# Layer-0 value projection and input packing, bias-table loads, and the attention/retention interleave of the two-layer hybrid decoder

A Trainium2 kernel in Tile, reviewed for correctness before it was run.

## The reference

~~~python
import math
import jax, jax.numpy as jnp
from jax import lax
import numpy as np
D_MODEL = 1024
BATCH = 1
SEQ = 256
DEPTH = 2
HEAD_DIM = 64
N_MIX_HEADS = D_MODEL // HEAD_DIM
CONV_WIDTH = D_MODEL // 4
CONV_GROUPS = CONV_WIDTH // HEAD_DIM
RET_HEADS = (N_MIX_HEADS - CONV_GROUPS) // 2
MOBA_HEADS = N_MIX_HEADS - CONV_GROUPS - RET_HEADS
RET_WIDTH = RET_HEADS * HEAD_DIM
MOBA_WIDTH = MOBA_HEADS * HEAD_DIM
IN_COLS = 4 * RET_WIDTH + 3 * MOBA_WIDTH + 3 * CONV_WIDTH
CONV_K = 3
RET_CHUNK = 128
MOBA_BLOCK = 256
MOBA_TOPK = 3
MOBA_Q_CHUNK = 16
REL_BUCKETS = 32
REL_MAX_DIST = 128
ROPE_BASE = 10000.0
D_FF = 256 * ((8 * D_MODEL // 3 + 255) // 256)
DN_ALPHA = (2.0 * DEPTH) ** 0.25
DN_BETA = (8.0 * DEPTH) ** -0.25
LN_EPS = 1e-5
kernel_name = "hybrid_retention_moba_shortconv_deepnorm"
F32 = jnp.float32
def layer_norm(x, g, b):
    xf = x.astype(F32)
    mu = jnp.mean(xf, axis=-1, keepdims=True)
    var = jnp.mean(jnp.square(xf - mu), axis=-1, keepdims=True)
    y = (xf - mu) * lax.rsqrt(var + LN_EPS)
    return (y * g.astype(F32) + b.astype(F32)).astype(x.dtype)
def causal_dwconv(x, w):
    K = w.shape[0]
    S = x.shape[1]
    xp = jnp.pad(x, ((0, 0), (K - 1, 0), (0, 0)))
    y = xp[:, 0:S] * w[0]
    for i in range(1, K):
        y = y + xp[:, i:i + S] * w[i]
    return y
def split_heads(t, n_heads):
    B, S, _ = t.shape
    return t.reshape(B, S, n_heads, HEAD_DIM).transpose(0, 2, 1, 3)
def merge_heads(t):
    B, H, S, dh = t.shape
    return t.transpose(0, 2, 1, 3).reshape(B, S, H * dh)
def rotary(t):
    S, dh = t.shape[2], t.shape[3]
    inv = ROPE_BASE ** (-jnp.arange(0, dh, 2, dtype=F32) / dh)
    ang = jnp.arange(S, dtype=F32)[:, None] * inv[None, :]
    cos, sin = jnp.cos(ang), jnp.sin(ang)
    t1, t2 = t[..., : dh // 2], t[..., dh // 2:]
    return jnp.concatenate([t1 * cos - t2 * sin, t1 * sin + t2 * cos], axis=-1)
def retention(q, k, v):
    B, H, S, dh = q.shape
    C = RET_CHUNK
    n = S // C
    log_g = jnp.log(1.0 - 2.0 ** (-5.0 - jnp.arange(H, dtype=F32)))
    idx = jnp.arange(C, dtype=F32)
    diff = idx[:, None] - idx[None, :]
    decay = jnp.where(diff >= 0, jnp.exp(jnp.maximum(diff, 0.0)[None] * log_g[:, None, None]), 0.0)
    xi = jnp.exp((idx + 1.0)[None, :] * log_g[:, None])
    zeta = jnp.exp((C - 1.0 - idx)[None, :] * log_g[:, None])
    g_chunk = jnp.exp(C * log_g)
    def to_chunks(t):
        return t.reshape(B, H, n, C, dh).transpose(2, 0, 1, 3, 4)
    def step(state, qkv):
        qc, kc, vc = qkv
        scores = jnp.einsum('bhcd,bhed->bhce', qc, kc) * decay[None]
        inner = jnp.einsum('bhce,bhev->bhcv', scores, vc)
        cross = jnp.einsum('bhcd,bhdv->bhcv', qc, state) * xi[None, :, :, None]
        state = state * g_chunk[None, :, None, None] + jnp.einsum(
            'bhcd,bhcv->bhdv', kc * zeta[None, :, :, None], vc)
        return state, inner + cross
    state0 = jnp.zeros((B, H, dh, dh), F32)
    _, out = lax.scan(step, state0, (to_chunks(q), to_chunks(k), to_chunks(v)))
    return out.transpose(1, 2, 0, 3, 4).reshape(B, H, S, dh)
def t5_bucket(dist):
    n = jnp.maximum(dist, 0)
    max_exact = REL_BUCKETS // 2
    nf = jnp.maximum(n, 1).astype(F32)
    large = max_exact + (jnp.log(nf / max_exact) / math.log(REL_MAX_DIST / max_exact)
                         * (REL_BUCKETS - max_exact)).astype(jnp.int32)
    large = jnp.minimum(large, REL_BUCKETS - 1)
    return jnp.where(n < max_exact, n, large)
def moba_attention(q, k, v, rel_bias):
    B, H, S, dh = q.shape
    L = MOBA_BLOCK
    nb = -(-S // L)
    pad = nb * L - S
    kp = jnp.pad(k, ((0, 0), (0, 0), (0, pad), (0, 0))).reshape(B, H, nb, L, dh)
    vp = jnp.pad(v, ((0, 0), (0, 0), (0, pad), (0, 0))).reshape(B, H, nb, L, dh)
    k_mean = jnp.mean(kp, axis=3)
    topk = min(MOBA_TOPK, nb)
    scale = dh ** -0.5
    rel_t = rel_bias.T.astype(F32)
    bi = jnp.arange(B)[:, None, None, None]
    hi = jnp.arange(H)[None, :, None, None]
    Qc = MOBA_Q_CHUNK
    nc = S // Qc
    q_chunks = q.reshape(B, H, nc, Qc, dh).transpose(2, 0, 1, 3, 4)
    def attend(args):
        qi, ci = args
        q_pos = ci * Qc + jnp.arange(Qc, dtype=jnp.int32)
        own = (ci * Qc) // L
        gate = jnp.einsum('bhqd,bhnd->bhqn', qi, k_mean)
        gate = jnp.where(jnp.arange(nb) < own, gate, -jnp.inf)
        _, sel = lax.top_k(gate, topk)
        sel_valid = jnp.arange(topk) < own
        kg = kp[bi, hi, sel]
        vg = vp[bi, hi, sel]
        k_pos_sel = sel[..., None] * L + jnp.arange(L, dtype=jnp.int32)
        b_sel = rel_t[hi[..., None], t5_bucket(q_pos[:, None, None] - k_pos_sel)]
        s_sel = jnp.einsum('bhqd,bhqjld->bhqjl', qi, kg) * scale + b_sel
        s_sel = jnp.where(sel_valid[:, None], s_sel, -jnp.inf)
        k_own = lax.dynamic_index_in_dim(kp, own, axis=2, keepdims=False)
        v_own = lax.dynamic_index_in_dim(vp, own, axis=2, keepdims=False)
        k_pos_own = own * L + jnp.arange(L, dtype=jnp.int32)
        dist_own = q_pos[:, None] - k_pos_own[None, :]
        b_own = rel_t[:, t5_bucket(dist_own)]
        s_own = jnp.einsum('bhqd,bhld->bhql', qi, k_own) * scale + b_own[None]
        s_own = jnp.where(dist_own >= 0, s_own, -jnp.inf)
        logits = jnp.concatenate([s_sel.reshape(B, H, Qc, topk * L), s_own], axis=-1)
        p = jax.nn.softmax(logits, axis=-1)
        p_sel = p[..., : topk * L].reshape(B, H, Qc, topk, L)
        p_own = p[..., topk * L:]
        return (jnp.einsum('bhqjl,bhqjld->bhqd', p_sel, vg)
                + jnp.einsum('bhql,bhld->bhqd', p_own, v_own))
    out = lax.map(attend, (q_chunks, jnp.arange(nc, dtype=jnp.int32)))
    return out.transpose(1, 2, 0, 3, 4).reshape(B, H, S, dh)
def head_group_norm(t):
    mu = jnp.mean(t, axis=-1, keepdims=True)
    var = jnp.mean(jnp.square(t - mu), axis=-1, keepdims=True)
    return (t - mu) * lax.rsqrt(var + LN_EPS)
def hybrid_mixer(h, w_in, conv_w, w_out, rel_bias):
    proj = h @ w_in
    o = np.cumsum([0, RET_WIDTH, RET_WIDTH, RET_WIDTH, RET_WIDTH,
                   MOBA_WIDTH, MOBA_WIDTH, MOBA_WIDTH, CONV_WIDTH, CONV_WIDTH, CONV_WIDTH])
    parts = [proj[..., int(o[i]):int(o[i + 1])] for i in range(10)]
    rq, rk, rv, rg, mq, mk, mv, cb, cc, ch = parts
    scale = HEAD_DIM ** -0.5
    q_r = rotary(split_heads(rq, RET_HEADS).astype(F32))
    k_r = rotary(split_heads(rk, RET_HEADS).astype(F32)) * scale
    v_r = split_heads(rv, RET_HEADS).astype(F32)
    y_ret = merge_heads(head_group_norm(retention(q_r, k_r, v_r))) * jax.nn.silu(rg.astype(F32))
    y_moba = merge_heads(moba_attention(split_heads(mq, MOBA_HEADS).astype(F32),
                                        split_heads(mk, MOBA_HEADS).astype(F32),
                                        split_heads(mv, MOBA_HEADS).astype(F32), rel_bias))
    y_conv = cb.astype(F32) * causal_dwconv(cc.astype(F32) * ch.astype(F32), conv_w.astype(F32))
    cat = jnp.concatenate([y_ret, y_moba, y_conv], axis=-1).astype(h.dtype)
    return cat @ w_out
def conv_ffn(h, w_up, ffn_conv_w, w_down):
    u = h @ w_up
    a, b = u[..., :D_FF], u[..., D_FF:]
    a = causal_dwconv(a, ffn_conv_w)
    return (jax.nn.gelu(a.astype(F32), approximate=False) * b.astype(F32)).astype(h.dtype) @ w_down
def setup_inputs(seed: int = 0) -> dict:
    key = jax.random.key(seed)
    ks = jax.random.split(key, 12)
    nrm = jax.random.normal
    x = nrm(ks[0], (BATCH, SEQ, D_MODEL), F32)
    w_in = nrm(ks[1], (DEPTH, D_MODEL, IN_COLS), F32) * D_MODEL ** -0.5
    conv_w = nrm(ks[2], (DEPTH, CONV_K, CONV_WIDTH), F32) * CONV_K ** -0.5
    w_out = nrm(ks[3], (DEPTH, D_MODEL, D_MODEL), F32) * (D_MODEL ** -0.5 * DN_BETA)
    ln1_g = 1.0 + 0.02 * nrm(ks[4], (DEPTH, D_MODEL), F32)
    ln1_b = 0.02 * nrm(ks[5], (DEPTH, D_MODEL), F32)
    w_up = nrm(ks[6], (DEPTH, D_MODEL, 2 * D_FF), F32) * D_MODEL ** -0.5
    ffn_conv_w = nrm(ks[7], (DEPTH, CONV_K, D_FF), F32) * CONV_K ** -0.5
    w_down = nrm(ks[8], (DEPTH, D_FF, D_MODEL), F32) * (D_FF ** -0.5 * DN_BETA)
    ln2_g = 1.0 + 0.02 * nrm(ks[9], (DEPTH, D_MODEL), F32)
    ln2_b = 0.02 * nrm(ks[10], (DEPTH, D_MODEL), F32)
    rel_bias = 0.2 * nrm(ks[11], (REL_BUCKETS, MOBA_HEADS), F32)
    return {"x": x, "w_in": w_in, "conv_w": conv_w, "w_out": w_out,
            "ln1_g": ln1_g, "ln1_b": ln1_b, "w_up": w_up, "ffn_conv_w": ffn_conv_w,
            "w_down": w_down, "ln2_g": ln2_g, "ln2_b": ln2_b, "rel_bias": rel_bias}
def reference(x, w_in, conv_w, w_out, ln1_g, ln1_b, w_up, ffn_conv_w, w_down, ln2_g, ln2_b, rel_bias):
    for l in range(DEPTH):
        mix = hybrid_mixer(x, w_in[l], conv_w[l], w_out[l], rel_bias)
        x = layer_norm(DN_ALPHA * x + mix, ln1_g[l], ln1_b[l])
        f = conv_ffn(x, w_up[l], ffn_conv_w[l], w_down[l])
        x = layer_norm(DN_ALPHA * x + f, ln2_g[l], ln2_b[l])
    return x
_drawn_inputs = setup_inputs
def setup_inputs(seed=0):
    import zlib
    import numpy as np
    out = dict(_drawn_inputs(seed))
    spreads = {}
    factors = {'rel_bias': 5.178}
    for name, (base, spread) in spreads.items():
        noise = np.random.default_rng([zlib.crc32(name.encode()), seed]).standard_normal(out[name].shape)
        drawn = base * np.exp(spread * noise) if base else spread * noise
        out[name] = __import__('jax').numpy.asarray(drawn.astype(out[name].dtype))
    for name, factor in factors.items():
        out[name] = (out[name] * factor).astype(out[name].dtype)
    return out
~~~

## The kernel before

This version passed the check below.

~~~python
import math
from contextlib import ExitStack, nullcontext
import numpy as np
import concourse.bass as bass
import concourse.tile as tile
from concourse import mybir
from concourse._compat import with_exitstack
F32 = mybir.dt.float32
F32R = mybir.dt.float32r
AF = mybir.ActivationFunctionType
ALU = mybir.AluOpType
PSUM = bass.MemoryType.PSUM
P = 128
D = 1024
T = 256
NT = T // P
DEPTH = 2
HD = 64
NH = 6
HW = NH * HD
CW = 256
DFF = 2816
KD = D // P
NF = DFF // P
BUCKETS = 32
MAX_DIST = 128
ALPHA = (2.0 * DEPTH) ** 0.25
EPS = 1e-5
MASKED = -1e30
FBLK = ["mq0", "mq1", "mq2", "mk0", "mk1", "mk2", "rq0", "rk0", "rq1", "rk1", "rq2", "rk2",
        "ch0", "cc0", "cb0", "ch1", "cc1", "cb1"]
VG = 256
NV = 2 * HW // VG
WO_ORDER = (6, 7, 3, 4, 5, 0, 1, 2)
SLOTS = 6
LOOKAHEAD = 5
TAIL = 4
LAST = 5
GSTEP = 3
FILL = (2, 1, 1, 2)
AT = ((7, 8), (7, 8), (6, 8), (20, 22))
WARM = 6
WIDE = range(3, 18)
HALVES = (slice(0, HD), slice(HD, P))
@with_exitstack
def hybrid_decoder(ctx: ExitStack, tc: tile.TileContext, x, xT, wv, wf, wt, w_out, wg, w_up, w_down,
                   conv_w, ffn_w, ln1_g, ln1_b, ln2_g, ln2_b, rel_bias,
                   c_ident, c_rot, c_decay, c_bucket, out):
    nc = tc.nc
    cp = ctx.enter_context(tc.tile_pool(name="cp", bufs=1))
    wp = ctx.enter_context(tc.tile_pool(name="wp", bufs=1))
    xp = ctx.enter_context(tc.tile_pool(name="xp", bufs=1))
    ap = ctx.enter_context(tc.tile_pool(name="ap", bufs=1))
    sp = ctx.enter_context(tc.tile_pool(name="sp", bufs=4))
    pa = ctx.enter_context(tc.tile_pool(name="pa", bufs=4, space=PSUM))
    pb = ctx.enter_context(tc.tile_pool(name="pb", bufs=4, space=PSUM))
    dp = ctx.enter_context(tc.tile_pool(name="dp", bufs=1, space=bass.MemoryType.DRAM))
    def acc():
        return pa.tile([P, 512], F32, name="acc", tag="acc")
    def att():
        return pb.tile([P, 512], F32, name="att", tag="att")
    def big(dtype, name):
        return wp.tile([P, 1024], dtype, name=name, tag="big", bufs=2 * TAIL)
    def raw():
        return wp.tile([P, 1024], F32, name="raw", tag="raw", bufs=5)
    def tokens(t):
        return slice(t * P, t * P + P)
    def split(dst_hi, dst_lo, src):
        nc.scalar.copy(dst_hi, src)
        nc.vector.tensor_sub(dst_lo, src, dst_hi.bitcast(F32))
    units = []
    for l in range(DEPTH):
        def add(key, src, held=False):
            units.append(((l,) + key, src, held))
        if l == 0:
            for k in range(KD):
                add(("v", k), wv[l, :, k // 4, :, k % 4, :].rearrange("g p c -> p g c"))
        else:
            for g in range(NV):
                for i in range(2):
                    add(("v", g, i), wv[l, g, i])
        for n in FBLK:
            add((n,), wf[l, FBLK.index(n)])
        for i in range(4):
            add(("rg", i), wt[l, :, 2 * i:2 * i + 2, :])
        for n, k in enumerate(WO_ORDER):
            add(("wo", k), w_out[l, k], n >= KD - TAIL)
        for i in range(4):
            add(("g", i), wg[l, i])
        for f in range(2, NF):
            for i in range(2):
                add(("up", f, i), w_up[l, f, :, i])
            for d in ((0, 1) if f == 2 else (f - 1,)):
                add(("dn", d), w_down[l, d], d >= NF - TAIL)
        add(("dn", NF - 1), w_down[l, NF - 1], True)
    index = {u[0]: i for i, u in enumerate(units)}
    ready = {}
    state = {"next": 0}
    def convert(key, hi, lo, r, n):
        m = n // 2 if key[1] in ("up", "dn") and key[2] < 4 else n
        for c in range(0, n, m):
            split(hi[:, c:c + m], lo[:, c:c + m], r[:, c:c + m])
    def prepare(upto):
        while state["next"] < min(upto, len(units)):
            key, src, held = units[state["next"]]
            r = raw()
            if held:
                hi, lo = big(F32R, "hhi"), big(F32R, "hlo")
            else:
                hi = wp.tile([P, 1024], F32R, name="whi", tag="whi", bufs=SLOTS)
                lo = wp.tile([P, 1024], F32R, name="wlo", tag="wlo", bufs=SLOTS)
            if len(src.shape) == 2:
                nc.sync.dma_start(r, src)
                convert(key, hi, lo, r, 1024)
            elif state["next"] < KD:
                load_first(state["next"], r, src, hi, lo)
            else:
                k, c = src.shape[1:]
                nc.sync.dma_start(r[:, :k * c].rearrange("p (k c) -> p k c", k=k), src)
                convert(key, hi, lo, r, k * c)
            ready[key] = (hi, lo)
            state["next"] += 1
            if state["next"] >= 7 and spread:
                spread.pop(0)()
    def weights(*key, ahead=LOOKAHEAD):
        prepare(index[key] + 1 + ahead)
        return ready.pop(key)
    def parts():
        x = xp.tile([P, KD, 2, T], F32R, name="xx", tag="xx")
        return x, x[:, :, 0, :], x[:, :, 1, :]
    xx, xh, xl = parts()
    def load_first(k, r, src, hi, lo):
        if k % 4 == 0:
            state["x"] = raw().rearrange("p (k t) -> p k t", k=4)
        xr = state["x"][:, k % 4]
        nc.sync.dma_start(xr, xT[:, k])
        split(xh[:, k], xl[:, k], xr)
        for a, b in ((0, 1), (1, NV)) if k == 0 else ((0, NV),):
            c = slice(a * VG, b * VG)
            nc.sync.dma_start(r[:, c].rearrange("p (g c) -> p g c", c=VG), src[:, a:b])
            split(hi[:, c], lo[:, c], r[:, c])
    xtok = xp.tile([P, NT, D], F32, name="xtok", tag="xtok", bufs=2)
    rel = cp.tile([BUCKETS + 1, NH], F32, name="rel")
    ident = cp.tile([P, P], F32, name="ident")
    rot = cp.tile([P, 2, T], F32, name="rot")
    cw = cp.tile([P, DEPTH, 2, 3], F32, name="cw")
    fw = cp.tile([P, DEPTH, NF, 3], F32, name="fw")
    mhalf = cp.tile([P, 2 * NH], F32, name="mhalf")
    nc.vector.memset(mhalf, -0.5)
    def warm_up():
        zero = cp.tile([P, P], F32, name="zero")
        nc.vector.memset(zero, 0.0)
        ps = att()
        for i in range(WARM):
            nc.tensor.matmul(ps[:, :P], zero, zero, start=True, stop=True)
    bias = cp.tile([P, NH, T], F32, name="bias")
    decay = cp.tile([P, NH, T], F32, name="decay")
    scratch = dp.tile([NH, HW], F32, name="scratch")
    def load_rows():
        pr = att()
        nc.tensor.matmul(pr[:NH, :HW], rel, bucket[:BUCKETS + 1, :], start=True, stop=True)
        nc.vector.tensor_copy(row[:NH, :], pr[:NH, :HW])
        nc.sync.dma_start(scratch, row[:NH, :])
    def load_bias(i):
        sa = scratch[:]
        nc.sync.dma_start(bias[:, 2 * i:2 * i + 2, :],
                          bass.AP(tensor=sa.tensor, offset=sa.offset + 2 * i * HW, ap=[[1, P], [HW, 2], [1, T]]))
    def load(*pairs):
        for dst, src in pairs:
            nc.sync.dma_start(dst, src)
    bucket = ap.tile([P, HW], F32, name="bucket", tag="t384", bufs=6)
    row = ap.tile([P, HW], F32, name="row", tag="t384", bufs=6)
    nc.vector.memset(rel, MASKED)
    xr = x.rearrange("(t p) d -> p t d", p=P)
    spread = [lambda: load((rel[:BUCKETS, :], rel_bias), (bucket[:BUCKETS + 1, :], c_bucket)),
              lambda: load((ident, c_ident), (rot, c_rot)),
              load_rows,
              lambda: load((cw, conv_w), (fw, ffn_w))]
    spread += [lambda i=i: load_bias(i) for i in range(3)]
    spread += [lambda i=i: load((decay[:, 3 * i:3 * i + 3, :], c_decay[:, 3 * i:3 * i + 3, :])) for i in range(2)]
    spread += [lambda i=i: load((xtok[:, i // 2, i % 2 * 512:i % 2 * 512 + 512],
                                 xr[:, i // 2, i % 2 * 512:i % 2 * 512 + 512])) for i in range(4)]
    warm_up()
    prepare(5)
    def bcast(src):
        t = xp.tile([P, D], F32, name="lnp", tag="lnp", bufs=2)
        nc.sync.dma_start(t, bass.AP(tensor=src.tensor, offset=src.offset, ap=[[0, P], [1, D]]))
        return t
    def rsqrt(dst, src, n):
        v = sp.tile([P, 2 * NH], F32, name="veps", tag="veps")
        nc.vector.tensor_scalar_add(v[:, :n], src, EPS)
        nc.gpsimd.tensor_tensor(dst, v[:, :n], mhalf[:, :n], op=ALU.pow)
    def mirrored(src, n):
        return bass.AP(tensor=src.tensor, offset=src.offset + P - 1, ap=[list(src.ap[0]), [P, n], [-1, P]])
    def mm3(ps, lhi, llo, rhi, rlo, first, last):
        nc.tensor.matmul(ps, lhi, rhi, start=first, stop=False)
        nc.tensor.matmul(ps, llo, rhi, start=False, stop=False)
        nc.tensor.matmul(ps, lhi, rlo, start=False, stop=last)
    def layer_norm(t, ps, xin, g, b, xout, store=None):
        st = sp.tile([P, 2, 6], F32, name="st", tag="st")
        for h in range(2):
            s = slice(512 * h, 512 * h + 512)
            nc.vector.scalar_tensor_tensor(xout[:, t, s], xin[:, t, s], ALPHA, ps[h], op0=ALU.mult, op1=ALU.add)
            nc.vector.bn_stats(st[:, h, :], xout[:, t, s])
        mv = sp.tile([P, 2], F32, name="mv", tag="mv")
        nc.vector.bn_aggr(mv, st)
        rstd = sp.tile([P, 1], F32, name="rstd", tag="rstd")
        rsqrt(rstd, mv[:, 1:2], 1)
        done = None
        for h in range(2):
            s = slice(512 * h, 512 * h + 512)
            with tc.issue_after(done.ins) if done and not store else nullcontext():
                nc.vector.scalar_tensor_tensor(xout[:, t, s], xout[:, t, s], mv[:, 0:1], g[:, s],
                                               op0=ALU.subtract, op1=ALU.mult)
            n = 256 if store and h and t else 512
            for a in range(512 * h, 512 * h + 512, n):
                s = slice(a, a + n)
                done = nc.vector.scalar_tensor_tensor(xout[:, t, s], xout[:, t, s], rstd, b[:, s],
                                                      op0=ALU.mult, op1=ALU.add)
                if store:
                    store(s)
    def fetch_table(func, after):
        nc.scalar.activation(sp.tile([P, 1], F32, name="table", tag="table", bufs=1), after[:, :1], func)
    def transpose_split(t, src, hi, lo, n, k0):
        ps = att()
        pv = ps.rearrange("p (k q) -> p k q", k=4)
        for j in range(n):
            nc.tensor.transpose(pv[:, j, :], src[:, j * P:(j + 1) * P], ident)
        split(hi[:, k0:k0 + n, tokens(t)], lo[:, k0:k0 + n, tokens(t)], pv[:, :n, :])
    vt = [big(F32, "v") for _ in range(NT)]
    banks = [acc(), acc(), acc(), acc(), att(), att()]
    for k in range(KD):
        hi, lo = weights(0, "v", k)
        for g in range(NV):
            c = slice(g * VG, g * VG + VG)
            for t in range(NT):
                mm3(banks[2 * g + t][:, :VG], xh[:, k, tokens(t)], xl[:, k, tokens(t)], hi[:, c], lo[:, c],
                    k == 0, k == KD - 1)
    for g in range(NV):
        for t in range(NT):
            nc.scalar.copy(vt[t][:, g * VG:g * VG + VG], banks[2 * g + t][:, :VG])
    for l in range(DEPTH):
        def token_group(name):
            ps = [acc() for _ in range(NT)]
            for i in range(4):
                hi, lo = weights(l, name, i)
                for t in range(NT):
                    for j in range(2):
                        k = 2 * i + j
                        c = slice(j * HW, j * HW + HW)
                        mm3(ps[t][:, :HW], xh[:, k, tokens(t)], xl[:, k, tokens(t)], hi[:, c], lo[:, c],
                            k == 0, k == KD - 1)
            return ps
        def feature_block(*name):
            hi, lo = weights(l, *name)
            ps = acc()
            for k in range(KD):
                c = slice(k * P, k * P + P)
                nc.tensor.matmul(ps[:, :T], hi[:, c], xh[:, k, :], start=k == 0, stop=False)
                nc.tensor.matmul(ps[:, :T], hi[:, c], xl[:, k, :], start=False, stop=False)
                nc.tensor.matmul(ps[:, :T], lo[:, c], xh[:, k, :], start=False, stop=k == KD - 1)
            return ps
        ch = xp.tile([P, KD, T], F32R, name="cath", tag="cath")
        cl = xp.tile([P, KD, T], F32R, name="catl", tag="catl")
        mv = [v[:, :HW] for v in vt]
        rv = [v[:, HW:2 * HW] for v in vt]
        class Pair:
            def __init__(self):
                a, b = big(F32R, "pair"), ap.tile([P, T], F32, name="plain", tag="plain", bufs=4)
                self.narrow, self.wide = b[:, :P], b[:, P:]
                self.narrow_hi, self.narrow_lo = a[:, :P], a[:, P:2 * P]
                self.wide_hi, self.wide_lo = a[:, 2 * P:4 * P], a[:, 4 * P:6 * P]
            def scores(self, ps, c128, c256):
                for lhs, rhs, c, first, last in (
                        (self.narrow, self.wide, c128, True, True),
                        (self.narrow_hi, self.wide_hi, c256, True, False),
                        (self.narrow_lo, self.wide_hi, c256, False, False),
                        (self.narrow_hi, self.wide_lo, c256, False, True)):
                    for r, p in zip(HALVES, ps):
                        nc.tensor.matmul(p[:, c], lhs[r], rhs[r], start=first, stop=last)
        def buf256(name):
            return ap.tile([P, T], F32, name=name, tag="b256", bufs=3)
        moba = [Pair() for _ in range(3)]
        for i, m in enumerate(moba):
            p = feature_block(f"mq{i}")[:, :T]
            q = buf256("q")
            nc.scalar.mul(m.narrow[:, None, :], mirrored(p[:, :P], 1), HD ** -0.5)
            nc.scalar.mul(q[:, None, :P], mirrored(p[:, P:], 1), HD ** -0.5)
            split(m.narrow_hi, m.narrow_lo, q[:, :P])
        for i, m in enumerate(moba):
            p = feature_block(f"mk{i}")[:, :T]
            nc.scalar.copy(m.wide, p[:, :P])
            split(m.wide_hi, m.wide_lo, p)
        if l == 0:
            fetch_table(AF.Exp, ident)
        ret = [Pair() for _ in range(3)]
        turned = []
        def projections():
            for j, m in enumerate(ret):
                for name in ("rq", "rk"):
                    p = []
                    for step in block_in_halves((f"{name}{j}",), p):
                        yield
                    a, b = rotary(p[0])
                    y = buf256("y")
                    if name == "rq":
                        nc.vector.tensor_add(y, a, b)
                        nc.scalar.copy(m.wide, y[:, P:])
                        split(m.wide_hi, m.wide_lo, y)
                    else:
                        nc.vector.tensor_add(y[:, :P], a[:, :P], b[:, :P])
                        nc.vector.tensor_add(m.narrow, a[:, P:], b[:, P:])
                        split(m.narrow_hi, m.narrow_lo, y[:, :P])
                    yield
                turned.append(j)
            for i in range(2):
                for step in short_conv(i):
                    yield
        def rotary(p):
            sw, a = buf256("sw"), buf256("a")
            for c in range(0, P, 32):
                d = c + 32 if c % HD == 0 else c - 32
                nc.scalar.copy(sw[c:c + 32], p[d:d + 32])
            nc.vector.tensor_mul(sw, sw, rot[:, 1, :])
            nc.vector.tensor_mul(a, p, rot[:, 0, :])
            return a, sw
        def block_in_halves(key, result, ahead=LOOKAHEAD):
            hi, lo = weights(l, *key, ahead=ahead)
            ps = acc()
            for k in range(KD):
                c = slice(k * P, k * P + P)
                nc.tensor.matmul(ps[:, :T], hi[:, c], xh[:, k, :], start=k == 0, stop=False)
                nc.tensor.matmul(ps[:, :T], hi[:, c], xl[:, k, :], start=False, stop=False)
                nc.tensor.matmul(ps[:, :T], lo[:, c], xh[:, k, :], start=False, stop=k == KD - 1)
                if k == KD // 2 - 1:
                    yield
            result.append(ps[:, :T])
        def short_conv(i):
            p = []
            for step in block_in_halves((f"ch{i}",), p):
                yield
            hsb = sp.tile([P, T], F32, name="hsb", tag="f256", bufs=6)
            nc.scalar.copy(hsb, p[0])
            yield
            for step in block_in_halves((f"cc{i}",), p):
                yield
            pr_ = sp.tile([P, T], F32, name="prod", tag="f256", bufs=6)
            nc.vector.tensor_mul(pr_, p[1], hsb)
            z = sp.tile([P, T], F32, name="z", tag="f256", bufs=6)
            nc.vector.tensor_scalar_mul(z, pr_, cw[:, l, i, 2:3])
            nc.vector.scalar_tensor_tensor(z[:, 1:], pr_[:, :T - 1], cw[:, l, i, 1:2], z[:, 1:],
                                           op0=ALU.mult, op1=ALU.add)
            nc.vector.scalar_tensor_tensor(z[:, 2:], pr_[:, :T - 2], cw[:, l, i, 0:1], z[:, 2:],
                                           op0=ALU.mult, op1=ALU.add)
            yield
            for step in block_in_halves((f"cb{i}",), p):
                yield
            y = sp.tile([P, T], F32, name="yc", tag="f256", bufs=6)
            nc.vector.tensor_mul(y, p[2], z)
            split(ch[:, 6 + i, :], cl[:, 6 + i, :], y)
            yield
        bulk = projections()
        def fill(n):
            for _ in range(n):
                next(bulk, None)
        prob = {}
        def moba_scores(j):
            banks = [att(), att()]
            moba[j].scores(banks, slice(0, P), slice(P, 3 * P))
            for h, ps in zip((2 * j, 2 * j + 1), banks):
                m = sp.tile([P, 4], F32, name="sm", tag="sm")
                pr_ = prob[h] = ap.tile([P, HW], F32, name="prob", tag="t384", bufs=6)
                for t, s, bs in ((0, slice(0, P), slice(P, T)), (1, slice(P, 3 * P), slice(0, T))):
                    nc.vector.tensor_tensor_reduce(pr_[:, s], ps[:, s], bias[:, h, bs], -1.0, 3e38,
                                                   op0=ALU.add, op1=ALU.min, accum_out=m[:, t:t + 1])
                    nc.scalar.activation(pr_[:, s], pr_[:, s], AF.Exp, bias=m[:, t:t + 1], scale=-1.0,
                                         accum_out=m[:, 2 + t:3 + t])
                rs = sp.tile([P, 2], F32, name="rs", tag="rs")
                nc.vector.reciprocal(rs, m[:, 2:4])
                for t, s in ((0, slice(0, P)), (1, slice(P, 3 * P))):
                    nc.vector.tensor_scalar_mul(pr_[:, s], pr_[:, s], rs[:, t:t + 1])
        def moba_transpose(j):
            for h in (2 * j, 2 * j + 1):
                pt = att()
                for i in range(3):
                    nc.tensor.transpose(pt[:, i * P:i * P + P], prob[h][:, i * P:i * P + P], ident)
                nc.scalar.copy(prob[h].rearrange("p (t q) -> p t q", t=3), mirrored(pt[:, :HW], 3))
        def moba_values(j):
            po = att()
            for t, s in ((0, slice(0, T)), (1, slice(T, 3 * P))):
                for h, r in zip((2 * j, 2 * j + 1), HALVES):
                    nc.tensor.matmul(po[r, t * P:T], mv[t][:, h * HD:h * HD + HD], prob[h][:, s],
                                     start=t == 0, stop=t == 1)
            split(ch[:, 3 + j, :], cl[:, 3 + j, :], po[:, :T])
        for i in range(NH // 2 + 2):
            if i < NH // 2:
                moba_scores(i)
            fill(FILL[0])
            if 0 <= i - 1 < NH // 2:
                moba_transpose(i - 1)
            fill(FILL[1])
            if 0 <= i - 2 < NH // 2:
                moba_values(i - 2)
        fetch_table(AF.Silu, prob[NH - 1])
        po = [att(), att()]
        rs_ = {}
        def retention_scores(j):
            banks = [att(), att()]
            ret[j].scores(banks, slice(T, 3 * P), slice(0, T))
            for h, ps in zip((2 * j, 2 * j + 1), banks):
                s = rs_[h] = ap.tile([P, HW], F32, name="rs", tag="t384", bufs=6)
                nc.vector.tensor_mul(s[:, 0:T], ps[:, 0:T], decay[:, h, :])
                nc.vector.tensor_mul(s[:, T:3 * P], ps[:, T:3 * P], decay[:, h, 0:P])
        def retention_values(h):
            s = rs_[h]
            c = slice(h * HD, h * HD + HD)
            nc.tensor.matmul(po[0][:, c], s[:, 0:P], rv[0][:, c], start=True, stop=True)
            nc.tensor.matmul(po[1][:, c], s[:, P:T], rv[0][:, c], start=True, stop=False)
            nc.tensor.matmul(po[1][:, c], s[:, T:3 * P], rv[1][:, c], start=False, stop=True)
        for j in range(NH // 2 + 1):
            if j < NH // 2:
                while len(turned) <= j:
                    next(bulk)
                if j == 0:
                    fill(FILL[2])
                retention_scores(j)
            fill(FILL[3])
            if j:
                retention_values(2 * j - 2)
                retention_values(2 * j - 1)
        mvr = sp.tile([P, NT * NH, 2], F32, name="gmv", tag="gmv", bufs=1)
        for t in range(NT):
            st = sp.tile([P, NH, 6], F32, name="gst", tag="gst", bufs=2)
            for h in range(NH):
                nc.vector.bn_stats(st[:, h, :], po[t][:, h * HD:h * HD + HD])
            for h in range(NH):
                nc.vector.bn_aggr(mvr[:, t * NH + h, :], st[:, h, :])
        grstd = sp.tile([P, NT * NH], F32, name="grstd", tag="grstd", bufs=1)
        rsqrt(grstd, mvr[:, :, 1], NT * NH)
        for _ in bulk:
            pass
        yn, gate = big(F32, "yn"), big(F32, "gate")
        for t, p in enumerate(token_group("rg")):
            c, g = slice(t * HW, t * HW + HW), slice(t * NH, t * NH + NH)
            y, gt = yn[:, c], gate[:, c]
            yv = y.rearrange("p (h d) -> p h d", h=NH)
            nc.vector.tensor_sub(yv, po[t][:, :HW].rearrange("p (h d) -> p h d", h=NH),
                                 mvr[:, g, 0:1].to_broadcast([P, NH, HD]))
            nc.vector.tensor_mul(yv, yv, grstd[:, g, None].to_broadcast([P, NH, HD]))
            nc.scalar.activation(gt, p[:, :HW], AF.Silu)
            nc.vector.tensor_mul(gt, gt, y)
            transpose_split(t, gt, ch, cl, 3, 0)
        fetch_table(AF.Gelu, gate)
        g1, b1 = bcast(ln1_g[l]), bcast(ln1_b[l])
        ps = [[acc() for _ in range(2)] for _ in range(NT)]
        def out_mm(t, h, hi, lo, src_h, src_l, first, last):
            c = slice(512 * h, 512 * h + 512)
            mm3(ps[t][h], src_h[:, tokens(t)], src_l[:, tokens(t)], hi[:, c], lo[:, c], first, last)
        def late_mm(t):
            return [lambda h=h, n=n: out_mm(t, h, *late[n], False, n == len(late) - 1)
                    for h in range(2) for n in range(len(late))]
        for n, k in enumerate(WO_ORDER[:-TAIL]):
            hi, lo = weights(l, "wo", k)
            for t in range(NT):
                for h in range(2):
                    out_mm(t, h, hi, lo, ch[:, k, :], cl[:, k, :], n == 0, False)
        late = [weights(l, "wo", k) + (ch[:, k, :], cl[:, k, :]) for k in WO_ORDER[-TAIL:]]
        gw = [weights(l, "g", i, ahead=SLOTS - 1 - i) for i in range(4)]
        x1 = xp.tile([P, NT, D], F32, name="x1", tag="xtok", bufs=2)
        xx, xh, xl = parts()
        def norm(t, xin, g, b, xout):
            layer_norm(t, ps[t], xin, g, b, xout)
        def turn(t, xout, h):
            transpose_split(t, xout[:, t, 512 * h:512 * h + 512], xh, xl, 4, 4 * h)
        def weave(steps, t, xout, at):
            for i, step in enumerate(steps):
                for h in range(2):
                    if at[h] == i:
                        turn(t, xout, h)
                step()
            for h in range(2):
                if at[h] >= len(steps):
                    turn(t, xout, h)
        for step in late_mm(0):
            step()
        norm(0, xtok, g1, b1, x1)
        weave(late_mm(1), 0, x1, AT[0])
        norm(1, xtok, g1, b1, x1)
        gsb = big(F32, "gsb")
        gp = [acc() for _ in range(NT)]
        ga, gb = acc(), acc()
        def first_up(t):
            def step(k):
                hi, lo = gw[k // 2]
                c = slice(k % 2 * 512, k % 2 * 512 + 512)
                mm3(gp[t], xh[:, k, tokens(t)], xl[:, k, tokens(t)], hi[:, c], lo[:, c], k == 0, k == KD - 1)
            return [lambda k=k: step(k) for k in range(KD)]
        def first_turn(t):
            for j, dst in enumerate((ga, ga, gb, gb)):
                c = (j % 2) * T + t * P
                nc.tensor.transpose(dst[:, c:c + P], gsb[:, t * 512 + j * P:t * 512 + j * P + P], ident)
        weave(first_up(0), 1, x1, AT[2])
        nc.scalar.copy(gsb[:, :512], gp[0])
        for k, step in enumerate(first_up(1)):
            if k == GSTEP:
                first_turn(0)
            step()
        nc.scalar.copy(gsb[:, 512:], gp[1])
        g2, b2 = bcast(ln2_g[l]), bcast(ln2_b[l])
        def gated(f, a, b):
            z = sp.tile([P, T], F32, name="za", tag="f256", bufs=6)
            nc.scalar.mul(z, a, fw[:, l, f, 2:3])
            nc.vector.scalar_tensor_tensor(z[:, 1:], a[:, :T - 1], fw[:, l, f, 1:2], z[:, 1:],
                                           op0=ALU.mult, op1=ALU.add)
            nc.vector.scalar_tensor_tensor(z[:, 2:], a[:, :T - 2], fw[:, l, f, 0:1], z[:, 2:],
                                           op0=ALU.mult, op1=ALU.add)
            nc.scalar.activation(z, z, AF.Gelu)
            hf = sp.tile([P, T], F32, name="hf", tag="f256", bufs=6)
            nc.vector.tensor_mul(hf, z, b)
            hh = sp.tile([P, T], F32R, name="hh", tag="hh", bufs=LAST + 1)
            hl = sp.tile([P, T], F32R, name="hl", tag="hl", bufs=LAST + 1)
            split(hh, hl, hf)
            return hh, hl
        def wide_block(*name):
            hi, lo = weights(l, *name)
            ps = acc()
            for k in range(KD):
                c = slice(k * P, k * P + P)
                nc.tensor.matmul(ps, hi[:, c], xx[:, k].rearrange("p s t -> p (s t)"), start=k == 0, stop=False)
                nc.tensor.matmul(ps[:, T:], lo[:, c], xx[:, k, 0, :], start=False, stop=k == KD - 1)
            y = buf256("feat")
            nc.scalar.copy(y, ps[:, T:])
            nc.vector.tensor_add(y, ps[:, :T], y)
            return y
        def up(f):
            if f in WIDE:
                a = wide_block("up", f, 0)
                return gated(f, a, wide_block("up", f, 1))
            a = feature_block("up", f, 0)[:, :T]
            return gated(f, a, feature_block("up", f, 1)[:, :T])
        a = []
        steps = block_in_halves(("up", 2, 0), a, 0)
        next(steps)
        first_turn(1)
        hs = {f: gated(f, ga[:, f * T:f * T + T], gb[:, f * T:f * T + T]) for f in range(2)}
        next(steps, None)
        hs[2] = gated(2, a[0], feature_block("up", 2, 1)[:, :T])
        ps = [[att() for _ in range(2)] for _ in range(NT)]
        def value_group(vt, vw, g, t):
            bank = []
            def step(k):
                if k == 0:
                    bank.append(acc())
                hi, lo = vw[g][k // 4]
                c = slice(k % 4 * VG, k % 4 * VG + VG)
                mm3(bank[0][:, :VG], xh[:, k, tokens(t)], xl[:, k, tokens(t)], hi[:, c], lo[:, c],
                    k == 0, k == KD - 1)
                if k == KD - 1:
                    nc.scalar.copy(vt[t][:, g * VG:g * VG + VG], bank[0][:, :VG])
            return [lambda k=k: step(k) for k in range(KD)]
        late = []
        for f in range(NF):
            if 1 < f < NF - 1:
                hs[f + 1] = up(f + 1)
            w = weights(l, "dn", f)
            hh, hl = hs.pop(f)
            if f >= NF - (TAIL if l + 1 < DEPTH else LAST):
                late.append(w + (hh, hl))
                continue
            for t in range(NT):
                for h in range(2):
                    out_mm(t, h, *w, hh, hl, f == 0, False)
        x2 = xp.tile([P, NT, D], F32, name="x2", tag="xtok", bufs=2)
        if l + 1 < DEPTH:
            fetch_table(AF.Exp, late[-1][2].bitcast(F32))
            vw = [[weights(l + 1, "v", g, i, ahead=SLOTS - 1 - 2 * g - i) for i in range(2)] for g in range(NV)]
            xx, xh, xl = parts()
            for step in late_mm(0):
                step()
            norm(0, x1, g2, b2, x2)
            weave(late_mm(1), 0, x2, AT[1])
            norm(1, x1, g2, b2, x2)
            vt = [big(F32, "v") for _ in range(NT)]
            for t in range(NT):
                steps = []
                for g in range(NV):
                    steps += value_group(vt, vw, g, t)
                if t == 0:
                    weave(steps, 1, x2, AT[3])
                else:
                    for step in steps:
                        step()
        else:
            for t in range(NT):
                for step in late_mm(t):
                    step()
                layer_norm(t, ps[t], x1, g2, b2, x2, lambda s: nc.sync.dma_start(out[tokens(t), s], x2[:, t, s]))
        xtok = x2
def _constants():
    f = np.float32
    inv = (f(10000.0) ** (-np.arange(0, HD, 2, dtype=f) / f(HD))).astype(f)
    ang = np.arange(T, dtype=f)[:, None] * inv[None, :]
    cos, sin = np.cos(ang).astype(f), np.sin(ang).astype(f)
    rot = np.stack([np.concatenate([cos.T] * 4), np.concatenate([-sin.T, sin.T] * 2)], 1)
    log_g = np.log(1.0 - 2.0 ** (-5.0 - np.arange(NH)))
    dist = np.arange(T)[None, :] - np.arange(P)[:, None]
    decay = np.where(dist[:, None, :] >= 0, np.exp(np.maximum(dist, 0)[:, None, :] * log_g[None, :, None]), 0.0)
    decay = decay * HD ** -0.5
    dist = 255 - np.arange(384)
    n = np.maximum(dist, 0)
    half = BUCKETS // 2
    large = half + (np.log(np.maximum(n, 1).astype(f) / f(half)) / f(math.log(MAX_DIST / half)) * f(half)).astype(np.int32)
    b = np.where(n < half, n, np.minimum(large, BUCKETS - 1))
    bucket = np.zeros((BUCKETS + 1, 384), f)
    for i in range(384):
        bucket[b[i] if dist[i] >= 0 else BUCKETS, i] = 1.0
    return {"c_ident": np.eye(P, dtype=f), "c_rot": np.ascontiguousarray(rot, dtype=f),
            "c_decay": np.ascontiguousarray(decay, dtype=f), "c_bucket": bucket}
def _lay_out(i):
    c = np.ascontiguousarray
    L = DEPTH
    o = np.cumsum([0] + [HW] * 7 + [CW] * 3)
    names = ["rq", "rk", "rv", "rg", "mq", "mk", "mv", "cb", "cc", "ch"]
    cols = {n: int(o[j]) for j, n in enumerate(names)}
    w = np.asarray(i["w_in"]).reshape(L, KD, P, -1).transpose(0, 2, 1, 3)
    wf = np.stack([w[..., cols[n[:2]] + P * int(n[2]):cols[n[:2]] + P * int(n[2]) + P] for n in FBLK], 1)
    wt = w[..., cols["rg"]:cols["rg"] + HW]
    wv = np.concatenate([w[..., cols[n]:cols[n] + HW] for n in ("mv", "rv")], -1)
    wv = wv.reshape(L, P, 2, KD // 2, NV, VG).transpose(0, 4, 2, 1, 3, 5)
    w_up = np.asarray(i["w_up"]).reshape(L, KD, P, 2, NF, P)
    wg = w_up[:, :, :, :, :2].reshape(L, 4, 2, P, 512).transpose(0, 1, 3, 2, 4)
    x = np.asarray(i["x"])[0]
    d = {
        "x": c(x),
        "xT": c(x.T.reshape(KD, P, T).transpose(1, 0, 2)),
        "wf": c(wf),
        "wt": c(wt),
        "wv": c(wv),
        "wg": c(wg),
        "w_out": c(np.asarray(i["w_out"]).reshape(L, KD, P, D)),
        "w_up": c(w_up.transpose(0, 4, 2, 3, 1, 5)),
        "w_down": c(np.asarray(i["w_down"]).reshape(L, NF, P, D)),
        "conv_w": c(np.asarray(i["conv_w"]).reshape(L, 3, 2, P).transpose(3, 0, 2, 1)),
        "ffn_w": c(np.asarray(i["ffn_conv_w"]).reshape(L, 3, NF, P).transpose(3, 0, 2, 1)),
    }
    for n in ("ln1_g", "ln1_b", "ln2_g", "ln2_b", "rel_bias"):
        d[n] = c(np.asarray(i[n]))
    d.update(_constants())
    return d
def kernel(**inputs):
    import concourse.bacc as _bacc
    from concourse.bass_utils import run_bass_kernel_spmd as _run
    nc = _bacc.Bacc("TRN2", target_bir_lowering=False, num_devices=1)
    arrays, args = {}, {}
    for name, a in _lay_out(inputs).items():
        arrays[f"in_{name}_dram"] = a
        args[name] = nc.dram_tensor(f"in_{name}_dram", a.shape, mybir.dt.from_np(a.dtype), kind="ExternalInput").ap()
    out = nc.dram_tensor("out_0_dram", (T, D), F32, kind="ExternalOutput").ap()
    with tile.TileContext(nc) as tc:
        hybrid_decoder(tc, **args, out=out)
    r = _run(nc, [arrays], core_ids=[0])
    return r.results[0]["out_0_dram"].reshape(1, T, D)
~~~

## The change

The value projection now runs as one 512-column group and one 256-column group instead of three of 256. For layer 0, each slice of x^T is packed with its weight slice so that one transfer brings both, except that the first slice is loaded in three pieces. The relative-bias table is built partway through that projection, and its round trip through DRAM moves to the GpSimd queue. MoBA scores, transposes and values are merged with retention scores into one five-trip loop that spreads the remaining projections evenly. Retention's value products are gathered at the end and issued as 64-column halves.

~~~diff
--- before.py
+++ after.py
@@ -28,23 +28,23 @@
 EPS = 1e-5
 MASKED = -1e30
 FBLK = ["mq0", "mq1", "mq2", "mk0", "mk1", "mk2", "rq0", "rk0", "rq1", "rk1", "rq2", "rk2",
         "ch0", "cc0", "cb0", "ch1", "cc1", "cb1"]
-VG = 256
-NV = 2 * HW // VG
+VG = ((0, 512), (512, 768))
 WO_ORDER = (6, 7, 3, 4, 5, 0, 1, 2)
 SLOTS = 6
 LOOKAHEAD = 5
 TAIL = 4
 LAST = 5
 GSTEP = 3
-FILL = (2, 1, 1, 2)
-AT = ((7, 8), (7, 8), (6, 8), (20, 22))
+FILL = 5
+AT = ((7, 8), (7, 8), (6, 8), (13, 15))
 WARM = 6
+BIAS_AT = 6
 WIDE = range(3, 18)
 HALVES = (slice(0, HD), slice(HD, P))
 @with_exitstack
-def hybrid_decoder(ctx: ExitStack, tc: tile.TileContext, x, xT, wv, wf, wt, w_out, wg, w_up, w_down,
+def hybrid_decoder(ctx: ExitStack, tc: tile.TileContext, x, xw, wva, wvb, wf, wt, w_out, wg, w_up, w_down,
                    conv_w, ffn_w, ln1_g, ln1_b, ln2_g, ln2_b, rel_bias,
                    c_ident, c_rot, c_decay, c_bucket, out):
     nc = tc.nc
     cp = ctx.enter_context(tc.tile_pool(name="cp", bufs=1))
@@ -73,13 +73,13 @@
         def add(key, src, held=False):
             units.append(((l,) + key, src, held))
         if l == 0:
             for k in range(KD):
-                add(("v", k), wv[l, :, k // 4, :, k % 4, :].rearrange("g p c -> p g c"))
+                add(("v", k), xw[k])
         else:
-            for g in range(NV):
-                for i in range(2):
-                    add(("v", g, i), wv[l, g, i])
+            for g, w in enumerate((wva, wvb)):
+                for i in range(w.shape[1]):
+                    add(("v", g, i), w[l - 1, i])
         for n in FBLK:
             add((n,), wf[l, FBLK.index(n)])
         for i in range(4):
             add(("rg", i), wt[l, :, 2 * i:2 * i + 2, :])
@@ -108,13 +108,13 @@
                 hi, lo = big(F32R, "hhi"), big(F32R, "hlo")
             else:
                 hi = wp.tile([P, 1024], F32R, name="whi", tag="whi", bufs=SLOTS)
                 lo = wp.tile([P, 1024], F32R, name="wlo", tag="wlo", bufs=SLOTS)
-            if len(src.shape) == 2:
+            if state["next"] < KD:
+                load_first(state["next"], r, src, hi, lo)
+            elif len(src.shape) == 2:
                 nc.sync.dma_start(r, src)
                 convert(key, hi, lo, r, 1024)
-            elif state["next"] < KD:
-                load_first(state["next"], r, src, hi, lo)
             else:
                 k, c = src.shape[1:]
                 nc.sync.dma_start(r[:, :k * c].rearrange("p (k c) -> p k c", k=k), src)
                 convert(key, hi, lo, r, k * c)
@@ -129,17 +129,14 @@
         x = xp.tile([P, KD, 2, T], F32R, name="xx", tag="xx")
         return x, x[:, :, 0, :], x[:, :, 1, :]
     xx, xh, xl = parts()
     def load_first(k, r, src, hi, lo):
-        if k % 4 == 0:
-            state["x"] = raw().rearrange("p (k t) -> p k t", k=4)
-        xr = state["x"][:, k % 4]
-        nc.sync.dma_start(xr, xT[:, k])
-        split(xh[:, k], xl[:, k], xr)
-        for a, b in ((0, 1), (1, NV)) if k == 0 else ((0, NV),):
-            c = slice(a * VG, b * VG)
-            nc.sync.dma_start(r[:, c].rearrange("p (g c) -> p g c", c=VG), src[:, a:b])
-            split(hi[:, c], lo[:, c], r[:, c])
+        pieces = ((0, T), (T, 2 * T), (2 * T, 4 * T))
+        for a, b in pieces if k == 0 else ((0, 4 * T),):
+            nc.sync.dma_start(r[:, a:b], src[:, a:b])
+        split(xh[:, k], xl[:, k], r[:, :T])
+        for a, b in pieces[1:] if k == 0 else ((T, 4 * T),):
+            split(hi[:, a - T:b - T], lo[:, a - T:b - T], r[:, a:b])
     xtok = xp.tile([P, NT, D], F32, name="xtok", tag="xtok", bufs=2)
     rel = cp.tile([BUCKETS + 1, NH], F32, name="rel")
     ident = cp.tile([P, P], F32, name="ident")
     rot = cp.tile([P, 2, T], F32, name="rot")
@@ -159,13 +156,13 @@
     def load_rows():
         pr = att()
         nc.tensor.matmul(pr[:NH, :HW], rel, bucket[:BUCKETS + 1, :], start=True, stop=True)
         nc.vector.tensor_copy(row[:NH, :], pr[:NH, :HW])
-        nc.sync.dma_start(scratch, row[:NH, :])
+        nc.gpsimd.dma_start(scratch, row[:NH, :])
     def load_bias(i):
         sa = scratch[:]
-        nc.sync.dma_start(bias[:, 2 * i:2 * i + 2, :],
-                          bass.AP(tensor=sa.tensor, offset=sa.offset + 2 * i * HW, ap=[[1, P], [HW, 2], [1, T]]))
+        nc.gpsimd.dma_start(bias[:, 2 * i:2 * i + 2, :],
+                            bass.AP(tensor=sa.tensor, offset=sa.offset + 2 * i * HW, ap=[[1, P], [HW, 2], [1, T]]))
     def load(*pairs):
         for dst, src in pairs:
             nc.sync.dma_start(dst, src)
     bucket = ap.tile([P, HW], F32, name="bucket", tag="t384", bufs=6)
@@ -173,11 +170,9 @@
     nc.vector.memset(rel, MASKED)
     xr = x.rearrange("(t p) d -> p t d", p=P)
     spread = [lambda: load((rel[:BUCKETS, :], rel_bias), (bucket[:BUCKETS + 1, :], c_bucket)),
               lambda: load((ident, c_ident), (rot, c_rot)),
-              load_rows,
               lambda: load((cw, conv_w), (fw, ffn_w))]
-    spread += [lambda i=i: load_bias(i) for i in range(3)]
     spread += [lambda i=i: load((decay[:, 3 * i:3 * i + 3, :], c_decay[:, 3 * i:3 * i + 3, :])) for i in range(2)]
     spread += [lambda i=i: load((xtok[:, i // 2, i % 2 * 512:i % 2 * 512 + 512],
                                  xr[:, i // 2, i % 2 * 512:i % 2 * 512 + 512])) for i in range(4)]
     warm_up()
@@ -227,19 +222,24 @@
         for j in range(n):
             nc.tensor.transpose(pv[:, j, :], src[:, j * P:(j + 1) * P], ident)
         split(hi[:, k0:k0 + n, tokens(t)], lo[:, k0:k0 + n, tokens(t)], pv[:, :n, :])
     vt = [big(F32, "v") for _ in range(NT)]
-    banks = [acc(), acc(), acc(), acc(), att(), att()]
+    banks = [[acc() for _ in range(NT)] for _ in VG]
     for k in range(KD):
         hi, lo = weights(0, "v", k)
-        for g in range(NV):
-            c = slice(g * VG, g * VG + VG)
+        for g in (1, 0):
+            n, c = VG[g][1] - VG[g][0], slice(0, T) if g else slice(T, 3 * T)
             for t in range(NT):
-                mm3(banks[2 * g + t][:, :VG], xh[:, k, tokens(t)], xl[:, k, tokens(t)], hi[:, c], lo[:, c],
+                mm3(banks[g][t][:, :n], xh[:, k, tokens(t)], xl[:, k, tokens(t)], hi[:, c], lo[:, c],
                     k == 0, k == KD - 1)
-    for g in range(NV):
+        if k == BIAS_AT:
+            load_rows()
+            for i in range(3):
+                load_bias(i)
+    for g in (1, 0):
+        a, b = VG[g]
         for t in range(NT):
-            nc.scalar.copy(vt[t][:, g * VG:g * VG + VG], banks[2 * g + t][:, :VG])
+            nc.scalar.copy(vt[t][:, a:b], banks[g][t][:, :b - a])
     for l in range(DEPTH):
         def token_group(name):
             ps = [acc() for _ in range(NT)]
             for i in range(4):
@@ -385,25 +385,14 @@
                 for i in range(3):
                     nc.tensor.transpose(pt[:, i * P:i * P + P], prob[h][:, i * P:i * P + P], ident)
                 nc.scalar.copy(prob[h].rearrange("p (t q) -> p t q", t=3), mirrored(pt[:, :HW], 3))
         def moba_values(j):
-            po = att()
+            po = acc()
             for t, s in ((0, slice(0, T)), (1, slice(T, 3 * P))):
                 for h, r in zip((2 * j, 2 * j + 1), HALVES):
                     nc.tensor.matmul(po[r, t * P:T], mv[t][:, h * HD:h * HD + HD], prob[h][:, s],
                                      start=t == 0, stop=t == 1)
             split(ch[:, 3 + j, :], cl[:, 3 + j, :], po[:, :T])
-        for i in range(NH // 2 + 2):
-            if i < NH // 2:
-                moba_scores(i)
-            fill(FILL[0])
-            if 0 <= i - 1 < NH // 2:
-                moba_transpose(i - 1)
-            fill(FILL[1])
-            if 0 <= i - 2 < NH // 2:
-                moba_values(i - 2)
-        fetch_table(AF.Silu, prob[NH - 1])
-        po = [att(), att()]
         rs_ = {}
         def retention_scores(j):
             banks = [att(), att()]
             ret[j].scores(banks, slice(T, 3 * P), slice(0, T))
@@ -413,22 +402,29 @@
                 nc.vector.tensor_mul(s[:, T:3 * P], ps[:, T:3 * P], decay[:, h, 0:P])
         def retention_values(h):
             s = rs_[h]
             c = slice(h * HD, h * HD + HD)
-            nc.tensor.matmul(po[0][:, c], s[:, 0:P], rv[0][:, c], start=True, stop=True)
-            nc.tensor.matmul(po[1][:, c], s[:, P:T], rv[0][:, c], start=True, stop=False)
-            nc.tensor.matmul(po[1][:, c], s[:, T:3 * P], rv[1][:, c], start=False, stop=True)
-        for j in range(NH // 2 + 1):
-            if j < NH // 2:
+            for t, k, q in ((0, 0, 0), (1, 0, P), (1, 1, T)):
+                for r in HALVES:
+                    nc.tensor.matmul(po[t][r, c], s[:, q + r.start:q + r.stop], rv[k][:, c], start=k == 0, stop=k == t)
+        pairs = NH // 2
+        for i in range(pairs + 2):
+            if i >= 2:
+                moba_values(i - 2)
+            if i < pairs:
+                moba_scores(i)
+            for j in {pairs: (0,), pairs + 1: range(1, pairs)}.get(i, ()):
                 while len(turned) <= j:
                     next(bulk)
-                if j == 0:
-                    fill(FILL[2])
                 retention_scores(j)
-            fill(FILL[3])
-            if j:
-                retention_values(2 * j - 2)
-                retention_values(2 * j - 1)
+            if 0 < i <= pairs:
+                moba_transpose(i - 1)
+            if i == pairs:
+                fetch_table(AF.Silu, prob[NH - 1])
+            fill(FILL)
+        po = [att(), att()]
+        for h in range(NH):
+            retention_values(h)
         mvr = sp.tile([P, NT * NH, 2], F32, name="gmv", tag="gmv", bufs=1)
         for t in range(NT):
             st = sp.tile([P, NH, 6], F32, name="gst", tag="gst", bufs=2)
             for h in range(NH):
@@ -550,14 +546,15 @@
             bank = []
             def step(k):
                 if k == 0:
                     bank.append(acc())
-                hi, lo = vw[g][k // 4]
-                c = slice(k % 4 * VG, k % 4 * VG + VG)
-                mm3(bank[0][:, :VG], xh[:, k, tokens(t)], xl[:, k, tokens(t)], hi[:, c], lo[:, c],
+                n, per = VG[g][1] - VG[g][0], KD // len(vw[g])
+                hi, lo = vw[g][k // per]
+                c = slice(k % per * n, k % per * n + n)
+                mm3(bank[0][:, :n], xh[:, k, tokens(t)], xl[:, k, tokens(t)], hi[:, c], lo[:, c],
                     k == 0, k == KD - 1)
                 if k == KD - 1:
-                    nc.scalar.copy(vt[t][:, g * VG:g * VG + VG], bank[0][:, :VG])
+                    nc.scalar.copy(vt[t][:, VG[g][0]:VG[g][1]], bank[0][:, :n])
             return [lambda k=k: step(k) for k in range(KD)]
         late = []
         for f in range(NF):
             if 1 < f < NF - 1:
@@ -572,9 +569,10 @@
                     out_mm(t, h, *w, hh, hl, f == 0, False)
         x2 = xp.tile([P, NT, D], F32, name="x2", tag="xtok", bufs=2)
         if l + 1 < DEPTH:
             fetch_table(AF.Exp, late[-1][2].bitcast(F32))
-            vw = [[weights(l + 1, "v", g, i, ahead=SLOTS - 1 - 2 * g - i) for i in range(2)] for g in range(NV)]
+            vw = [[weights(l + 1, "v", g, i, ahead=SLOTS - 1 - n - i) for i in range(m)]
+                  for g, (n, m) in enumerate(((0, wva.shape[1]), (wva.shape[1], wvb.shape[1])))]
             xx, xh, xl = parts()
             for step in late_mm(0):
                 step()
             norm(0, x1, g2, b2, x2)
@@ -582,9 +580,9 @@
             norm(1, x1, g2, b2, x2)
             vt = [big(F32, "v") for _ in range(NT)]
             for t in range(NT):
                 steps = []
-                for g in range(NV):
+                for g in range(len(VG)):
                     steps += value_group(vt, vw, g, t)
                 if t == 0:
                     weave(steps, 1, x2, AT[3])
                 else:
@@ -625,18 +623,21 @@
     w = np.asarray(i["w_in"]).reshape(L, KD, P, -1).transpose(0, 2, 1, 3)
     wf = np.stack([w[..., cols[n[:2]] + P * int(n[2]):cols[n[:2]] + P * int(n[2]) + P] for n in FBLK], 1)
     wt = w[..., cols["rg"]:cols["rg"] + HW]
     wv = np.concatenate([w[..., cols[n]:cols[n] + HW] for n in ("mv", "rv")], -1)
-    wv = wv.reshape(L, P, 2, KD // 2, NV, VG).transpose(0, 4, 2, 1, 3, 5)
+    wva = wv[1:, ..., :512].reshape(L - 1, P, 4, 2, 512).transpose(0, 2, 1, 3, 4)
+    wvb = wv[1:, ..., 512:].reshape(L - 1, P, 2, 4, 256).transpose(0, 2, 1, 3, 4)
     w_up = np.asarray(i["w_up"]).reshape(L, KD, P, 2, NF, P)
     wg = w_up[:, :, :, :, :2].reshape(L, 4, 2, P, 512).transpose(0, 1, 3, 2, 4)
     x = np.asarray(i["x"])[0]
     d = {
         "x": c(x),
-        "xT": c(x.T.reshape(KD, P, T).transpose(1, 0, 2)),
+        "xw": c(np.concatenate([x.T.reshape(KD, P, T), wv[0, ..., 512:].transpose(1, 0, 2),
+                                wv[0, ..., :512].transpose(1, 0, 2)], -1)),
         "wf": c(wf),
         "wt": c(wt),
-        "wv": c(wv),
+        "wva": c(wva),
+        "wvb": c(wvb),
         "wg": c(wg),
         "w_out": c(np.asarray(i["w_out"]).reshape(L, KD, P, D)),
         "w_up": c(w_up.transpose(0, 4, 2, 3, 1, 5)),
         "w_down": c(np.asarray(i["w_down"]).reshape(L, NF, P, D)),
~~~

## The check

The check is the build for the chip, then a run in the instruction-level simulator with its race detector on. The run must end, and the outputs must be finite and agree with the reference within bounds. The ways it can end:

A. it passes
B. a data race: two accesses to the same memory (SBUF, PSUM or DRAM) that nothing orders, a PSUM bank conflict among them
C. a semaphore race: a wait that different increments can meet, or an increment or clear that is not ordered with a wait and can change what the wait sees
D. deadlock or hang: instructions wait on each other for ever, whether the build finds the cycle, the simulator stops, or the run times out
E. NaN or inf turns up in an output or on the way
F. wrong values: finite, but they differ from the reference by more than the check allows
G. a read of memory that was never written or still holds another tile's data, or an access out of bounds
H. the build refuses the kernel: no space, an operand or instruction that the hardware rules do not allow, or a check of the builder such as low-precision accumulation
I. the chip stops the program with an error

## The review, before the run

**Layout.** `xw[k]` holds x^T in 0:256, value columns 512:768 in 256:512, and columns 0:512 in 512:1024.
- `load_first` splits `r[:, :T]` into `xh/xl` and `r[:, T:4T]` into `hi/lo[:, 0:768]`.
- The loop reads `slice(0, T)` for g=1 (256 wide) and `slice(T, 3 * T)` for g=0 (512 wide). Both match `VG`.
- `hi` columns 768:1024 are never written and never read.
- `prepare` tests `state["next"] < KD` first, so the two-dimensional `xw[k]` cannot take the generic path.
- Layer 1: `wva[0, i]` is [P,2,512] with `per = 2`, and `wvb[0, i]` is [P,4,256] with `per = 4`. `k % per * n` addresses both correctly.

**Weight slots (6).** Layer 1 has 4 + 2 value units. `ahead=SLOTS - 1 - n - i` gives 5,4,3,2 and then 1,0, so every call prepares exactly to base+6. Elsewhere consumption follows unit order, and no other `weights` call falls between the halves of an open bulk block.

**Bulk generator.** There are four yields per retention pair and six per `short_conv`, 24 in all. `fill(5)` over five trips makes 25 calls, and `next(bulk, None)` absorbs the end. `turned` gains 0, 1, 2 at calls 5, 9 and 13, so all three are present before `retention_scores(0)` at i=3.

**`plain` (4 slots, 6 tiles).** This is the tightest count.
- ret[0] takes the fourth slot.
- ret[1] is first written at call 6, after `moba_scores(0)` released moba[0].
- ret[2] is first written at call 10, in trip i=1, after `moba_scores(1)` released moba[1].

**`t384` (6 slots).**
- In layer 0, prob[4] and prob[5] reuse `bucket` and `row`, which are finished by then.
- rs 0,1 come after `moba_values(0)` and `moba_values(1)`.
- rs 2..5 come after `moba_values(2)`, which frees the last two probs. Six rs tiles are then live, exactly the limit.
- `fetch_table(AF.Silu, prob[NH - 1])` reads prob[5] after its transpose and before its release.

**`big` (8).** Two v tiles and six pairs fill it. The first held `wo` tiles appear at `weights(rg, 3)`, after every score and value matmul.

**PSUM.**
- The layer-0 projection takes all four `acc` banks; the bias matmul takes an `att` bank.
- `moba_values` now uses `acc`, beside at most one open bulk block.
- In the loop each `att` tile is read right after it is written. `po` is first written only after the last score tile, then shares `att` with the gate transposes as before.

**Retention values.** Each 64-row half covers two quadrants. The Trainium skill's PSUM page says a starting matmul clears written bits over the bank in only the quadrants it writes. For `po[1]` the order is start r0, start r1, add r0, add r1, so r1's start leaves r0's bits alone. The next head's start clears bits of finished columns but leaves their data. `start=k == 0, stop=k == t` is right for all three products. `moba_values` already used this half-partition pattern in fp32, so the operand form is proven.

**Bias round trip: least trusted.** The skill's DMA page says two DMAs on one queue are not ordered for a read after a write, so queue placement cannot provide the ordering. `load_bias` must wait for the `scratch` write through the DRAM tile's tracked dependency. The view still uses `sa.tensor`, and its largest offset from `2 * i * HW` is 127+384+255 = 766, inside two rows. It is the same view that passed on the sync queue. No cast is involved. Only four GpSimd DMAs exist, and the later GpSimd `pow` work can only queue behind them. `rel` and `bucket` are loaded when `next` reaches 7, at k=1, long before `BIAS_AT = 6`.

**Remaining order.** `moba_transpose(j)` always precedes `moba_values(j)` by one trip. `AT[3] = (13, 15)` fits 16 steps, so both halves of token tile 1 are turned before the t=1 steps read them. No use of `NV`, `xT`, the old `wv` argument or an indexed `FILL` remains. Numerics differ only in grouping; the accumulation order over k is unchanged.

Chances: A 91%, B 2%, C 1%, D 2%, E 0.5%, F 1%, G 1%, H 1%, I 0.5%.

Forecast: A.

## The result

The version passed the check. It also gave the right result on a Trainium2 chip.

## Why

**The scratch round trip.** `load_rows` writes `scratch`, and `load_bias` reads it through a hand-built pattern on `sa.tensor`. Both now use `nc.gpsimd.dma_start`. Being on one queue does not order them. The order has to come from the dependency kept for the DRAM tile, and the race detector reported nothing.

The pattern stays in bounds. For i=2 the offset is 4·384 = 1536, the furthest reach is 127+384+255 = 766, and 2302 is below 6·384 = 2304. Handing the read a view that is not tied to `scratch` would have removed the tracked order; that was not run.

**The inputs of the bias matmul.** `rel` and `bucket` are the first entry of `spread`, issued when `state["next"]` reaches 7, which is k=1. `load_rows` is called at `k == BIAS_AT`, which is 6. Its product goes to an `att` bank, while `banks` holds all four `acc` banks.

**The packed first loads.** `xw` stores x^T, then value columns 512:768, then 0:512. `load_first` shifts the weights left by T. The loop reads `slice(0, T) if g else slice(T, 3 * T)`, so the 256-wide group is first in `hi` and `lo`, as packed. Packing columns 0:512 before 512:768 without changing the two slices would keep every shape legal but pair weights with the wrong output columns, which by the arithmetic means finite wrong values; that was not run. Columns 768:1024 of `hi` and `lo` are unwritten and no line reads them.

**Retention in halves.** A starting matmul clears the written bits over the whole bank, in the quadrants it writes. Within one head, `po[1]` sees start on rows 0:64, start on rows 64:128, then the two adds. The second start touches other quadrants, so both adds find their bits set.

`start=k == 0, stop=k == t` gives the right flags for all three products, and each head ends before the next head's start. Issuing all heads' k=0 products before any k=1 product would have broken this. A later head's start would clear the earlier head's bits, and its add would overwrite its partial sum. That order was not run.

**Slots in the merged loop.** `plain` has four slots for six tiles. The fifth tile, for ret[1], is first written at generator call 6. The sixth, for ret[2], is first written at call 10. With `FILL = 5` both fall in trip i=1, after `moba_scores(0)` and `moba_scores(1)` in code order, so moba[0] and moba[1] are finished.

`t384` has six slots. In trip i=4, `moba_values(i - 2)` stands before the scores of retention pairs 1 and 2, so prob[4] and prob[5] are done when the last four score tiles need room. Six retention tiles then fill the tag exactly. A seventh live tile would have had to wait; what that would do was not run.

**The generator count.** There are 24 yields and 25 fill calls. `turned` grows at calls 5, 9 and 13, and trip i=3 begins after 15 calls, so every pair is turned before `retention_scores`. Even with a smaller fill, `while len(turned) <= j` would pull the missing work in first.

**Layer-1 values.** The six value units fill the six `whi` and `wlo` slots. `SLOTS - 1 - n - i` makes each call prepare to the same point, base+6. The old expression `2 * g + i`, kept with the new four-plus-two split, would have asked for two further units in the second group. `AT[3] = (13, 15)` lies inside 16 steps, and `weave` would turn late indices after the loop anyway.

**Not settled.** One pass does not show how much slack each order has, nor which of these slips would end in a stall, a hang or wrong numbers.

## On a chip

One queue does not order a read after a write through DRAM, and the completion semaphore does; this rests on the Trainium skill's DMA page. Here the version also gave the right result on a Trainium2 chip, though one right result does not show that every timing is covered.

## The review in hindsight

The forecast was right. The deciding step was counting the merged loop instead of judging its shape. The yields per pair fixed the call at which each retention pair's `plain` tile is first written. Those calls, placed against `moba_scores`, closed the `plain` limit, and the place of `moba_values` before the retention scores closed the `t384` limit.

The second useful step was writing out the order of starts and adds in `po[1]` and comparing quadrants, which answers the obvious worry about two open groups in one bank.

The place named as least trusted, the `scratch` round trip, was closed by reasoning rather than by a line: "must wait for the `scratch` write through the DRAM tile's tracked dependency". The kernel text does not show that dependency. The earlier pass with the same view on the sync queue made it likely, and the result bears it out. The review marked the place as least trusted, so this is no real flaw.

## What to carry to other kernels

When work is moved between trips of an interleaved loop, count the generator steps and find the trip in which each tile of a tight tag is first written, then check that the last reader of the slot's former tile stands earlier in the code. When a matmul is cut into partition halves that share a bank, write out the sequence of starts and adds and check that no start falls, in the same quadrants, between another group's start and its last add. When a DRAM write and its read-back change queue together, look for the dependency that orders them, because the shared queue does not.
